# A change to a kernel

A Trainium2 kernel in raw Bass. Each change is traced through the code before it is run; then its result is given, and at the end why.

## The inputs

From the reference program:

~~~python
D_MODEL = 2048
BATCH = 1
SEQ = 256
DEPTH = 2
N_MIXERS = 2
N_RET_LAYERS = (DEPTH + 1) // 2
N_GDN_LAYERS = DEPTH // 2
N_MEM = 256
MIX_WIDTH = 2 * D_MODEL
TOK_WIDTH = 3 * MIX_WIDTH // 4
MEM_WIDTH = MIX_WIDTH - TOK_WIDTH
QK_HEAD_DIM = 128
N_QK_HEADS = TOK_WIDTH // 256
QK_WIDTH = N_QK_HEADS * QK_HEAD_DIM
RET_V_HEAD_DIM = TOK_WIDTH // N_QK_HEADS
GDN_V_HEAD_DIM = 128
N_GDN_V_HEADS = TOK_WIDTH // GDN_V_HEAD_DIM
GDN_GQA = N_GDN_V_HEADS // N_QK_HEADS
MEM_HEADS = 4
MEM_HEAD_DIM = MEM_WIDTH // MEM_HEADS
CONV_WIDTH = 4
CHUNK = 64
ROPE_BASE = 10000.0
CONV_CH = 2 * QK_WIDTH + TOK_WIDTH
RET_COLS = CONV_CH + MEM_WIDTH + MIX_WIDTH
GDN_COLS = RET_COLS + 2 * N_GDN_V_HEADS
DEEPNORM_ALPHA = (2.0 * DEPTH) ** 0.25
DEEPNORM_BETA = (8.0 * DEPTH) ** -0.25
LN_EPS = 1e-5
NORM_EPS = 1e-6
DEPTH_2 = 1
MIX_WIDTH_2 = D_MODEL
POOL_WIDTH = MIX_WIDTH_2 // 2
POOL_WINDOWS = (2, 4, 8, 16)
POOL_GROUP = POOL_WIDTH // len(POOL_WINDOWS)
HGRN_HEAD_DIM = 128
def setup_inputs(seed=0):
    out = dict(first_inputs(seed))
    for name, value in second_inputs(seed + 1).items():
        if name != "x":
            out[name + "_2"] = value
    return out
def setup_inputs(seed=0):
    import zlib
    import numpy as np
    out = dict(_drawn_inputs(seed))
    spreads = {}
    factors = {'ret_norm_g': 8.0,
     'gdn_norm_g': 21.652,
     'pool_b_2': 5.017,
     'mem': 3.738,
     'w_mem_kv': 3.703}
    for name, (base, spread) in spreads.items():
        noise = np.random.default_rng([zlib.crc32(name.encode()), seed]).standard_normal(out[name].shape)
        drawn = base * np.exp(spread * noise) if base else spread * noise
        out[name] = jnp.asarray(drawn.astype(out[name].dtype))
    for name, factor in factors.items():
        out[name] = (out[name] * factor).astype(out[name].dtype)
    return out
~~~

## The kernel

This version passes the check below. Parts that the changes do not touch are left out, as marked.

~~~python
import math
from contextlib import ExitStack
import numpy as np
import concourse.bass as bass
from concourse import mybir
P = 128
SEQ, D = 256, 2048
TT = SEQ // P
MIX = 2 * D
TOK = 3 * MIX // 4
MEMW = MIX - TOK
QKW = TOK // 2
CONV = 2 * QKW + TOK
NVH = TOK // P
COL = 512
KB = 4
# ... lines 17 to 19 left out
BR = GROUPS + MGROUPS
# ... lines 21 to 26 left out
LEVELS = [2 ** i for i in range(7)]
# ... lines 28 to 33 left out
C_ID, C_TRI, C_SAME, C_OWN, C_LV = 0, P, 2 * P, 3 * P, 4 * P
SQ = 8
# ... lines 36 to 53 left out
        size, at = LEVELS[n], C_PAIR + pair_columns(n)
# ... lines 55 to 60 left out
        at = C_DEC + h * 2 * P
# ... lines 62 to 65 left out
        at = C_POOL + n * 3 * P
# ... lines 67 to 72 left out
PHASES = [
# ... lines 74 to 76 left out
    ("ret", GROUPS, [["o0"], ["o1"], ["s0", "ba"], ["s1", "bb"]]),
    ("att0", MGROUPS, [["ba"], ["bb"], ["s0", "o0"], ["s1", "o1"]]),
    ("mem1", 1, turned_fills()),
    ("kv1", 1, [[], [], [], []]),
# ... lines 81 to 90 stand in the diff
    ("hgrn", 2, [
        ["fa", "ga", "d0"] + [f"l{s}" for s in LEVELS[0::2]] + ["o0"],
        ["fb", "gb", "d1"] + [f"l{s}" for s in LEVELS[1::2]] + ["o1"],
        ["ka", "qa", "x", "ba"], ["kb", "qb", "tb", "bb"]]),
    ("pool", 2, [["da"], ["db"], ["ya"], ["yb"]]),
    ("h3", 1, turned_fills()),
    ("mlp", FFG, [["ba"], ["bb"], [], []]),
]
def fill(phase, step, g=0):
    for bank in range(4):
        before = 0
        for name, rounds, steps in PHASES:
            if name == phase and step in steps[bank]:
                return bank, g * len(steps[bank]) + (before + steps[bank].index(step) + 1)
            before += rounds * len(steps[bank])
    raise KeyError((phase, step))
# ... lines 107 to 112 left out
U_GDN = U_KV1 + 4
# ... lines 114 to 121 left out
W_GDN = W_KV1 + 4
# ... lines 123 to 125 left out
B_L1, B_HG, B_MLP = BR, 2 * BR, 2 * BR + 4
def build(nc, x_in, mem_in, pos_in, w_ret, ret_g, w_gdn, conv_w, a_log, dt_bias, gdn_g, w_kv, w_out,
# ... lines 128 to 132 left out
    with ExitStack() as ctx:
# ... lines 134 to 154 left out
        n0, n1 = sb("n0", 1024), sb("n1", 1024)
        zs, br = sb("zs", 1024), sb("br", 1024)
        cb = sb("cb", 4 * (SEQ + 3))
        cv, sq = sb("cv", 1024), sb("sq", 1024)
        kn, vn, st = sb("kn", COL), sb("vn", COL), sb("st", COL)
# ... lines 160 to 165 left out
        ident, tri, same = (cst[:, c:c + P] for c in (C_ID, C_TRI, C_SAME))
        own, place = cst[:, C_OWN:C_OWN + P // SQ], cst[:, C_OWN + P // SQ:C_OWN + P // SQ + SQ]
        near, inv = sb("near", 8 * SQ), sb("inv", 8 * SQ)
        s_inv, s_low, s_val, s_state, s_eps, s_root, s_out, s_tail = (
            scales[:, a:b] for a, b in ((0, 4), (4, 12), (12, 20), (20, 24), (24, 28), (28, 32), (32, 40), (40, 44)))
# ... lines 171 to 175 left out
        accs = [psum(f"acc{p}") for p in range(2)]
        banks = [psum(f"bank{p}") for p in range(2)]
# ... lines 178 to 184 left out
        filled = [sem(f"filled{b}") for b in range(4)]
        emptied = [sem(f"emptied{b}") for b in range(4)]
# ... lines 187 to 269 left out
            def wide(m, w, col):
                for j in range(4):
                    load(m, j,
                         (lambda v: v[:, 0:2, :], w[COL * j:COL * j + 256, ds(col, COL)]),
                         (lambda v: v[:, 2:4, :], w[COL * j + 256:COL * j + COL, ds(col, COL)]))
# ... lines 275 to 321 left out
            def layer(m, w, wo):
                wide_qk(m, w, 0)
                wide(m + 1, w, 2 * QKW)
                wide(m + 2, w, CONV + MEMW)
                with sp.Fori(1, GROUPS) as g:
                    at = 4 * g + (m - 1)
                    wide_qk(at, w, g)
                    wide(at + 1, w, 2 * QKW + COL * g)
                    wide(at + 2, w, CONV + MEMW + COL * g)
                    tall(at + 3, wo, COL * (g - 1))
                m += 3 + 4 * (GROUPS - 1)
                for g in range(MGROUPS):
                    wide(m, w, CONV + COL * g)
                    wide(m + 1, w, CONV + MEMW + TOK + COL * g)
                    m += 2
                for b in range(MGROUPS + 1):
                    tall(m + b, wo, COL * (GROUPS - 1 + b))
# ... lines 339 to 375 left out
        def _(pe):
# ... lines 377 to 425 left out
            def wide(m, pair, taken, added, between=None):
                if not (isinstance(taken, int) and taken == 0):
                    pe.wait_ge(wide_taken, 2 * taken)
                if not (isinstance(added, int) and added <= 0):
                    pe.wait_ge(out_added, 2 * added)
                for j in range(4):
                    sub(m, j, a_hi, a_lo, 4 * j, pair, j == 0, j == 3, between)
            def in_place(phase, step, g=0):
                b, n = fill(phase, step, g)
                pe.wait_ge(emptied[b], n)
# ... lines 436 to 454 left out
            def take(phase, step, g=0):
                b, n = fill(phase, step, g)
                if not (isinstance(n, int) and n == 1):
                    pe.wait_ge(emptied[b], n - 1)
                return bank[b], filled[b]
# ... lines 460 to 489 left out
                def between(q):
                    if q in (0, 1, 3):
                        turn_chunk((1, 2, None, 3)[q])
                    if more:
                        more(q)
# ... lines 495 to 531 left out
            def gdn_gates_turned():
# ... lines 533 to 537 left out
                tr.then_inc(done, 1)
# ... lines 539 to 548 left out
            def gdn_keys(g):
                pe.wait_ge(s["silu_done"], 3 * g + 1)
# ... lines 551 to 553 left out
                for h in range(2):
                    at = COL + h * SEQ
                    tr = pe.transpose(dst[:, h * P:(h + 1) * P], cv[:, at:at + P], ident)
                tr.then_inc(done, 1)
            def pairs(step, g, off):
                dst, done = take("gdn", step, g)
                for t in range(TT):
                    for h in range(2):
                        at = h * SEQ + t * P
                        mm = pe.matmul(dst[:, (2 * t + h) * P:(2 * t + h + 1) * P], cv[:, COL + at:COL + at + P],
                                       cv[:, off + at:off + at + P], start=True, stop=True)
                mm.then_inc(done, 1)
            def gdn_queries(g):
                pe.wait_ge(s["squared"], 2 * g + 2)
                dst, done = take("gdn", "ss", g)
                for n, off in enumerate((COL, 0)):
                    for t in range(TT):
                        for h in range(2):
                            at = off + h * SEQ + t * P
                            c = 4 * n + 2 * t + h
                            mm = pe.matmul(dst[:, c:c + 1], sq[:, at:at + P], ones[:, 0:1], start=True, stop=True)
                mm.then_inc(done, 1)
# ... lines 576 to 579 left out
            def gdn_level_p(g, n):
# ... lines 581 to 587 left out
                for hh in range(4):
# ... lines 589 to 591 left out
                    mm = pe.matmul(dst[:, hh * P:(hh + 1) * P], merged(n)[:, hh * P:(hh + 1) * P], right, start=True, stop=True)
                mm.then_inc(done, 1)
            def gdn_level_n(g, n):
                size = LEVELS[n]
                in_place("gdn", f"p{size}", g)
                dst, done = take("gdn", f"n{size}", g)
                for hh in range(4):
# ... lines 599 to 601 left out
                    mm = pe.matmul(dst[:, hh * P:(hh + 1) * P], pi[:, hh * P:(hh + 1) * P], right, start=True, stop=True)
                mm.then_inc(done, 1)
# ... lines 604 to 619 stand in the diff
                    in_place("gdn", "n64", g)
                    per_head("vn0", g, lambda hh: head(0, xi, hh), n1[:, 0:COL])
                if n == 1:
                    pe.wait_ge(s["tail_ready"], g + 1)
                    in_place("gdn", "kn", g)
                    dst, done = take("gdn", "st", g)
                    for h in range(2):
                        mm = pe.matmul(dst[:, h * SEQ:(h + 1) * SEQ], kn[:, h * P:(h + 1) * P], xi[:, h * SEQ:(h + 1) * SEQ],
                                       start=True, stop=True)
                    mm.then_inc(done, 1)
                    in_place("gdn", "vn0", g)
# ... lines 631 to 644 stand in the diff
                if n == 4:
                    in_place("gdn", "vn1", g)
                    per_head("o1", g, lambda hh: head(1, dt_, hh), vn)
            def att_scores(phase, g):
                pe.wait_ge(s["att_q_turned"], n_att(phase) + g + 1)
                for t in range(TT):
                    dst, done = take(phase, f"s{t}", g)
                    for h in range(2):
                        for k in range(2):
                            c = 2 * h + k
                            mm = pe.matmul(dst[:, h * SEQ:(h + 1) * SEQ], cv[:, c * SEQ + t * P:c * SEQ + (t + 1) * P],
                                           mk[:, (4 * g + c) * SEQ:(4 * g + c + 1) * SEQ], start=k == 0, stop=k == 1)
                    mm.then_inc(done, 1)
            def n_att(phase):
                return 0 if phase == "att0" else MGROUPS
            def att_out(phase, g):
                pe.wait_ge(s["att_p_turned"], n_att(phase) + g + 1)
                for t in range(TT):
                    dst, done = take(phase, f"o{t}", g)
                    for h in range(2):
                        for k in range(2):
                            at = h * COL + k * SEQ + t * P
                            v = k * 1024 + g * COL + h * SEQ
# ... lines 668 to 694 stand in the diff
                body(0, 0, True)
                body(1, 1)
# ... lines 697 to 722 left out
            def gdn_steps(g, q):
# ... lines 724 to 727 left out
                if q == 17:
                    pe.wait_ge(s["silu_done"], 3 * g + 2)
                    pairs("qk", g, 0)
# ... lines 731 to 733 left out
                    gdn_base(g)
                if q in (23, 25, 27, 29):
# ... lines 736 to 743 stand in the diff
                pe.wait_ge(wide_taken, 2 * (W_HG + 4 * g + 1 + n))
                turn_natural("hgrn", (("fa", "fb"), ("qa", "qb"))[n], g, (n0, n1)[n])
            def hgrn_diagonal(g):
                in_place("hgrn", "qa", g)
                in_place("hgrn", "qb", g)
                pe.wait_ge(s["ksc_ready"], g + 1)
                for t in range(TT):
                    dst, done = take("hgrn", f"d{t}", g)
                    for hh in range(4):
                        at = hh * SEQ + t * P
                        mm = pe.matmul(dst[:, hh * P:(hh + 1) * P], lw[:, at:at + P], cv[:, at:at + P], start=True, stop=True)
                    mm.then_inc(done, 1)
            def hgrn_level(g, n):
                pe.wait_ge(s["lev_ready"], 8 * g + n + 1)
                ks, qs = (xi, ui)[n % 2], dn[:, (n % 2) * COL:(n % 2 + 1) * COL]
                dst, done = take("hgrn", "x" if n == 7 else f"l{LEVELS[n]}", g)
                for hh in range(4):
                    c = slice(hh * P, (hh + 1) * P)
                    left = ks[:, hh * SEQ:hh * SEQ + P] if n == 7 else ks[:, c]
                    mm = pe.matmul(dst[:, c], left, qs[:, c], start=True, stop=True)
                mm.then_inc(done, 1)
            def hgrn_turn_back(g):
                in_place("hgrn", "l64", g)
                dst, done = take("hgrn", "tb", g)
                for hh in range(4):
                    at = (2 * hh + 1) * P
                    tr = pe.transpose(dst[:, hh * P:(hh + 1) * P], dt_[:, at:at + P], ident)
                tr.then_inc(done, 1)
            def hgrn_out(g):
# ... lines 773 to 775 left out
                for t in range(TT):
                    dst, done = take("hgrn", f"o{t}", g)
                    for hh in range(4):
# ... lines 779 to 782 left out
                        mm = pe.matmul(to, own, (vn, st)[t][:, at:at + P], start=t == 0, stop=True)
                    mm.then_inc(done, 1)
            def pool_bands(g):
# ... lines 786 to 788 left out
                for n, step in enumerate(("da", "db")):
                    dst, done = take("pool", step, g)
                    band = big[:, 2048 + (2 * g + n) * 384:2048 + (2 * g + n + 1) * 384]
                    for k in range(2):
# ... lines 793 to 795 left out
                        mm = pe.matmul(dst[:, k * SEQ + P:(k + 1) * SEQ], src[:, COL + c:COL + c + P], band[:, 2 * P:384],
                                       start=False, stop=True)
                    mm.then_inc(done, 1)
            def pool_maps(g):
                in_place("pool", "da", g)
                in_place("pool", "db", g)
                for n, step in enumerate(("ya", "yb")):
                    dst, done = take("pool", step, g)
                    for c in range(2):
                        for k in range(2):
                            at = 4096 + ((2 * g + n) * 2 + k) * SEQ + c * P
                            mm = pe.matmul(dst[:, c * SEQ:(c + 1) * SEQ], big[:, at:at + P],
                                           cv[:, (2 * n + k) * SEQ:(2 * n + k + 1) * SEQ], start=k == 0, stop=k == 1)
                    mm.then_inc(done, 1)
            def turn_columns(q):
                if q == 5:
                    pe.wait_ge(s["rows_loaded"], 16 * N_LOADS)
                    for r, rows in enumerate((N_ROWS, 96, 96)):
                        tr = pe.transpose(acc[1][0][:, r * P:r * P + rows], zs[0:rows, r * P:(r + 1) * P], ident[0:rows, 0:rows])
                    tr.then_inc(s["cols_turned"], 1)
# ... lines 816 to 829 left out
            kv_units("kv1", U_KV1, W_KV1, 4 * B_L1, lambda q: turn_mem("mem1", 1, 3) if q == 1 else None, "mem1", 2,
                     lambda c: turn_x("x1", x_sb, 1, c))
            def gate_steps(q):
                if q == 0:
                    in_place("x1", "f6")
                    in_place("x1", "f7")
                    gdn_gates()
                if q == 1:
# ... lines 838 to 847 stand in the diff
                    hgrn_level(g, (q - 8) // 2)
# ... lines 849 to 854 left out
            def beside(n):
                def between(q):
                    for g in range(2):
                        hgrn_steps(g, 8 * (n - 2 - 4 * g) + q)
# ... lines 859 to 894 left out
        def _(act):
# ... lines 896 to 932 left out
            def full(phase, step, g=0):
                b, n = fill(phase, step, g)
                act.wait_ge(filled[b], n)
# ... lines 936 to 1003 left out
            def root(n, dst, src, count, scale):
                act.wait_ge(s["stats"], n)
# ... lines 1006 to 1026 stand in the diff
                            z_out(phase, g, at + 2, pair)
                        steps(g, 24 + q, at, pair)
                    if first:
                        unit(at, first_steps, 2)
# ... lines 1031 to 1038 stand in the diff
                        unit(at + 2, in_z)
                        unit(at + 3, in_out)
# ... lines 1041 to 1051 left out
                def weights(g):
                    if g:
                        act.wait_ge(s["att_p_turned"], n_att(att) + g)
                    for t in range(TT):
                        bk, done = full(att, f"s{t}", g)
                        act.wait_ge(s["mneg"], 2 * (n_att(att) + g) + t + 1)
# ... lines 1058 to 1097 left out
            def is_first(g):
                return isinstance(g, int) and g == 0
            def z_out(phase, g, m, pair):
                if not is_first(g):
                    b, n = fill(phase, "ba", g - 1)
                    act.wait_ge(filled[b], n)
                wide_out(m, pair, ACT.Silu, tiles(zs))
            def ret_steps(g, n, at, pair):
                if n == 10:
                    if not is_first(g):
                        b, c = fill("ret", "s1", g - 1)
                        act.wait_ge(emptied[b], c)
                    decays(g)
                if n == 18:
                    if not is_first(g):
                        b, c = fill("ret", "o1", g - 1)
                        act.wait_ge(filled[b], c)
# ... lines 1115 to 1119 left out
            def first_tap(dst, tile, step, g):
                b, n = fill("gdn", step, g)
                act.wait_ge(filled[b], n)
# ... lines 1123 to 1127 left out
            def silu(buf, n, g):
                c = slice(n * COL, (n + 1) * COL)
                act.activation(buf[:, c], buf[:, c], ACT.Silu).then_inc(s["silu_done"], 1)
# ... lines 1131 to 1145 left out
            def gdn_steps(g, n, at, pair):
                if n == (8 if is_first(g) else 0):
                    if is_first(g):
                        act.wait_ge(s["sums_stored"], 16)
                    else:
# ... lines 1151 to 1157 stand in the diff
                    act.wait_ge(s["rows_here"], 16 * g + 16)
                    for t in range(TT):
                        for hh in range(4):
                            c = slice(t * COL + hh * P, t * COL + (hh + 1) * P)
                            at_g = TT * NVH + t * NVH + hh
                            bias = gates[:, at_g:at_g + 1] if is_first(g) else gates[:, ds(4 * g + at_g, 1)]
# ... lines 1164 to 1166 left out
                if n == 13:
                    act.wait_ge(s["taps_ready"], g + 1)
                    if not is_first(g):
                        b, c = fill("gdn", "qs", g - 1)
                        act.wait_ge(filled[b], c)
                    first_tap(cv, 2, "k", g).then_inc(s["conv_begun"], 1)
                    first_tap(cv, 0, "q", g).then_inc(s["conv_begun"], 1)
                if n == 15:
                    for i, step in ((1, "k"), (0, "q")):
                        b, c = fill("gdn", step, g)
                        act.wait_ge(emptied[b], c)
                        silu(cv, i, g)
                        act.wait_ge(s["silu_done"], 3 * g + 2 - i)
                        c = slice(i * COL, (i + 1) * COL)
                        act.activation(sq[:, c], cv[:, c], ACT.Square).then_inc(s["squared"], 1)
                if n == 17:
                    copy_out("gdn", "kn", g, kn[:, 0:2 * P], lambda b: b[:, 0:2 * P])
                if n == 18:
                    b, c = fill("gdn", "ss", g)
                    act.wait_ge(filled[b], c)
                    act.activation(s_root, bank[b][:, 0:4], ACT.Sqrt, bias=eps_sb[:, 1:2]).then_inc(s["key_root"], 1)
                if n == 18:
                    if not is_first(g):
                        b, c = fill("gdn", "o1", g - 1)
                        act.wait_ge(filled[b], c)
                    wide_out(at + 1, 1 - pair, ACT.Copy, tiles(n1), taken=W_GDN + 3 * g + 1)
                if n == 21:
                    first_tap(sq, 4, "va", g).then_inc(s["conv_begun"], 1)
                    first_tap(sq, 6, "vb", g).then_inc(s["conv_begun"], 1)
# ... lines 1196 to 1203 left out
                if n == 24:
                    for i, step in enumerate(("va", "vb")):
# ... lines 1206 to 1213 stand in the diff
                        to = t * COL + hh * P
                        op = act.activation(n1[:, to:to + P], b[:, hh * P:(hh + 1) * P], ACT.Copy,
                                            scale=s_val[:, 4 * t + hh:4 * t + hh + 1])
                    op.then_inc(done, 1)
                if n == 36:
                    b, done = full("gdn", "vn0", g)
# ... lines 1220 to 1230 left out
                if n == 41:
                    act.wait_ge(s["norms_arg"], g + 1)
                    act.activation(s_out, s_out, ACT.Sqrt).then_inc(s["out_root"], 1)
                if n == 42:
                    act.wait_ge(s["norms_ready"], g + 1)
# ... lines 1236 to 1335 left out
            act.activation(zs[0:n48, 0:SEQ], b[0:n48, 0:SEQ], ACT.Copy).then_inc(emptied[fill("gates", "abt")[0]], 1)
            def gate_steps(q):
# ... lines 1338 to 1348 left out
            def gate_sums(q):
# ... lines 1350 to 1355 left out
                act.activation(sq[0:n48, 0:P], b[0:n48, 0:P], ACT.Copy).then_inc(done, 1)
                act.wait_ge(done, fill("gates", "turned")[1])
# ... lines 1358 to 1364 stand in the diff
            layer_norm(1)
            turned_unit(U_HG, "h2", U_ATT1 + 7, C_MP)
            def hgrn_steps(g, q):
# ... lines 1368 to 1370 left out
                if q == -6:
                    if g == 0:
                        act.wait_ge(s["inverse_rms"], 1)
# ... lines 1374 to 1387 stand in the diff
                        act.activation(bank[to][:, :], dn[:, n * COL:(n + 1) * COL], ACT.Ln).then_inc(filled[to], 1)
                if q == 7 + g:
                    for n, step in enumerate(("qa", "qb")):
                        copy_out("hgrn", step, g, cv[:, n * COL:(n + 1) * COL])
                if q == 10:
                    wide_out(u + 2, 0, ACT.Copy, lambda t: (vn, st)[t][:, :], 0)
                if q == 18:
                    wide_out(u + 3, 1, ACT.Sigmoid, tiles(zs), 0)
                for n in range(8):
                    if q == (8 + 2 * n if n else 9):
# ... lines 1398 to 1400 left out
                        else:
                            for step in ("qa", "qb"):
                                b, c = fill("hgrn", step, g)
                                act.wait_ge(emptied[b], c)
                        act.activation(banks[1][:, :], (sq, br)[n % 2][:, :], ACT.Exp).then_inc(s["lev_exp"], 1)
# ... lines 1406 to 1409 left out
            def beside(n):
                def between(q):
                    for g in range(2):
                        hgrn_steps(g, 8 * (n - 2 - 4 * g) + q)
                return between
            def pool_parts(g):
                act.wait_ge(s["pool_mapped"], g + 1)
                act.activation(a_hi[:, g * KB * SEQ:(g + 1) * KB * SEQ], (sq, br)[g][:, :], ACT.Copy).then_inc(s["pool_hi"], 1)
# ... lines 1418 to 1420 left out
            def in_o0(q):
# ... lines 1422 to 1424 left out
                if q == 6:
                    b, c = fill("hgrn", "o1", 1)
                    act.wait_ge(filled[b], c)
# ... lines 1428 to 1435 left out
            def in_o1(q):
                if q == 2:
                    wide_out(U_P0 + 2, 1, ACT.Copy, tiles(n1), 0)
                if q == 5:
                    b, c = fill("pool", "yb", 0)
                    act.wait_ge(filled[b], c)
# ... lines 1442 to 1486 left out
        def _(dve):
# ... lines 1488 to 1494 left out
            def turned(phase, step, g):
                b, n = fill(phase, step, g)
                dve.wait_ge(filled[b], n)
            def copied(phase, step, g=0):
                b, n = fill(phase, step, g)
                dve.wait_ge(emptied[b], n)
            def a_part(f, phase, count, scale=None):
                b, done = full(phase, f"f{f}")
                dve.wait_ge(a_hi_in, 8 * count + f + 1)
# ... lines 1504 to 1541 left out
            def squares(buf, order):
                return buf.rearrange(f"p ({order} c) -> p b t c", t=TT, b=KB)
# ... lines 1544 to 1553 left out
            def turn_out(phase, g, src, rows=range(4), steps=("ba", "bb")):
                (a, na), (b, nb) = (fill(phase, step, g) for step in steps)
                dst = banks[a // 2][:, :]
                for i in rows:
                    if i == 0:
                        for bk, n in ((a, na), (b, nb)):
                            if not (isinstance(n, int) and n == 1):
                                dve.wait_ge(emptied[bk], n - 1)
                    if i < 3:
                        turn_rows(dst, src, i)
                    else:
# ... lines 1565 to 1570 stand in the diff
                        dve.wait_ge(s["first_tile"], early)
                    else:
# ... lines 1573 to 1582 left out
            def ret_rotate(g, at, pair, first):
# ... lines 1584 to 1604 left out
                turn(lw, cv[:, :]).then_inc(s["qk_turned"], 1)
# ... lines 1606 to 1632 left out
            def ret_end(g, i):
# ... lines 1634 to 1646 left out
                turn_out("ret", g, br)
                b_parts("ret", g, i, ret_scale)
            def ret_scale(k):
# ... lines 1650 to 1656 stand in the diff
                        if tap == 2:
                            dve.wait_ge(s["conv_begun"], begun + i)
                        b, done = full("gdn", step, g)
                        for k in range(2):
                            at, tile = 64 + 8 * tap + first + k, (first + k) % 4
                            y = dst[:, tile * SEQ + shift:(tile + 1) * SEQ]
                            last = stt(out=y, in0=b[:, k * SEQ:(k + 1) * SEQ - shift], scalar=small[:, at:at + 1], in1=y,
                                       op0=MUL, op1=ADD)
                        if not tap:
# ... lines 1666 to 1673 stand in the diff
                    dve.tensor_copy(taps[:, :, 0:2], src[:, :, ds(2 * g, 2)])
                    dve.tensor_copy(taps[:, :, 2:4], src[:, :, ds(2 * g + 12, 2)])
                    last = dve.tensor_copy(taps[:, :, 4:8], src[:, :, ds(4 * g + 24, 4)])
                last.then_inc(s["taps_ready"], 1)
            def gdn_decay(g):
                dve.wait_ge(s["decay_ready"], g + 1)
                tt(by(dt_[:, :], 8), by(dn[:, :], 8), spread(tri, 8), MUL)
            rows = by(inv[:, :], 8)
            own_square = own.unsqueeze(1).unsqueeze(3).to_broadcast([P, 8, P // SQ, SQ])
            def gdn_lower(g):
                ss, ss_done = full("gdn", "ss", g)
                dve.wait_ge(s["key_root"], g + 1)
                dve.reciprocal(s_inv, s_root)
                ts(s_eps, ss[:, 4:8], EPS / QSCALE ** 2, EPS * EPS / QSCALE ** 2, MUL, ADD).then_inc(ss_done, 1)
# ... lines 1688 to 1702 left out
                kk, kk_done = full("gdn", "kk", g)
# ... lines 1704 to 1709 left out
                wide = by(pi[:, :], 8).rearrange("p m (b j) -> p m b j", j=SQ)
# ... lines 1711 to 1720 left out
            def gdn_base(g):
# ... lines 1722 to 1740 left out
                qk, qk_done = full("gdn", "qk", g)
# ... lines 1742 to 1746 left out
            def gdn_mid(g, adds):
                gdn_lower(g)
                dve.tensor_copy(rows, spread(place, 8))
                conv(sq, g, 4 * g + 3, (("va", 4), ("vb", 6)))
                gdn_base(g)
                for n in range(3, 7):
# ... lines 1753 to 1766 stand in the diff
                               in1=per(1, n1, hh), op0=MUL, op1=ADD)
                last.then_inc(done, 1)
            def gdn_sum(g):
                a, a_done = full("gdn", "qs", g)
                tt(by(xi[:, 0:COL], 4), by(a[:, :], 4), small[:, 28:32].unsqueeze(2).to_broadcast([P, 4, P]), MUL).then_inc(a_done, 1)
                dve.drain()
                b, _ = full("gdn", "o1", g)
                tt(b[:, :], b[:, :], xi[:, 0:COL], ADD)
# ... lines 1775 to 1785 stand in the diff
                dve.drain()
                dve.tensor_reduce(small[:, 218:226], by(tmp[:, :], 8), AX.X, ADD).then_inc(s["stats"], 1)
                between()
                dve.wait_ge(s["root_ready"], n + 1)
                dve.reciprocal(small[:, 234:242], small[:, 226:234])
# ... lines 1791 to 1823 left out
            def att_q(n, g, m, w):
                dve.wait_ge(sub_used, 8 * (m + 2 * g) + 8)
                dve.wait_ge(wide_taken, 2 * (w + 2 * g))
                turn(cv, accs[0][:, :]).then_inc(wide_taken, 2)
# ... lines 1828 to 1852 left out
            def ret_layer_body(g, at, pair, first=False):
                if not first:
# ... lines 1855 to 1877 stand in the diff
            def gdn_end(g, i, between):
                gdn_sum(g)
                gdn_out(g)
                between()
# ... lines 1882 to 1886 left out
            def layer(m, w, b0, body, end, att, n_att, beside=lambda j: None):
                body(0, m, 0, True)
                body(1, m + 3, 1)
                with dve.Fori(0, (GROUPS - 2) // 2) as r:
                    for g, pair in ((2 * r + 2, 0), (2 * r + 3, 1)):
                        body(g, 4 * g + (m - 1), pair)
                m += 3 + 4 * (GROUPS - 1)
                w += 3 * GROUPS
                b = b0 + GROUPS
                end(GROUPS - 1, b - 1, lambda: att_q(n_att, 0, m, w))
                att_largest(att, 0)
                att_weights(att, 0)
                att_gate(att, 0, w)
                turn_out(att, 0, br)
                att_q(n_att, 1, m, w)
                att_largest(att, 1)
                att_weights(att, 1)
                b_parts(att, 0, b, held=8)
                m += 4
                add(m, 0, 0, x_sb)
                add(m, 1, 0, x_sb)
                att_gate(att, 1, w)
                add(m, 2, 0, x_sb)
                turn_out(att, 1, br, (0, 1))
                add(m, 3, 0, x_sb)
                turn_out(att, 1, br, (2, 3))
                add(m + 1, 0, 0, x_sb)
                b_parts(att, 1, b + 1, held=12)
                for j in range(1, 4):
                    add(m + 1, j, 0, x_sb)
                m += 2
                def column_stats(j, tiles):
                    dve.drain()
                    for t in tiles:
                        at = 170 + 6 * (4 * t + j)
                        dve.bn_stats(small[:, at:at + 6], x_sb[:, t * D + j * COL:t * D + (j + 1) * COL])
                for j in range(3):
                    add(m, j, 0, x_sb)
                    column_stats(j, range(TT))
                    beside(j)
                for t in range(TT):
                    add(m, 3, 0, x_sb, (t,), 1 + n_att // 2)
                    column_stats(3, (t,))
                beside(3)
                dve.drain()
# ... lines 1932 to 2243 left out
~~~

## The check

Each version is built for the chip and then run in the instruction-level simulator with its race detector on. The run must end, and the outputs must be finite and agree with the reference within bounds. A version can fail by a data race, a semaphore race, a deadlock, NaN or inf, wrong values, a read of memory that it has not written, or a refusal by the build. The simulator fills memory that was never written with NaN and refuses most reads of bytes that still belong to an earlier tile.

## Change 1, to the kernel above

~~~diff
--- before.py
+++ after.py
@@ -81,10 +81,10 @@
     ("x1", 1, turned_fills()),
     ("gates", 1, [["abt", "ab"], ["cum"], ["last"], ["turned"]]),
     ("gdn", GROUPS, [
-        ["q", "kk", "rep"] + [f"p{s}" for s in LEVELS[3:]] + ["vn0", "qs"],
-        ["k", "kn", "ss", "va"] + [f"n{s}" for s in LEVELS[3:]] + ["o0", "o1"],
-        ["qk", "va2", "st", "vn1", "ba"],
-        ["vb", "vb2", "ks", "bb"],
+        ["q", "kk", "rep"] + [f"p{s}" for s in LEVELS[3:]] + ["vn0"],
+        ["k", "kn", "ss", "va"] + [f"n{s}" for s in LEVELS[3:]],
+        ["qk", "va2", "st", "ks", "vn1", "ba"],
+        ["vb", "vb2", "o0", "qs", "o1", "bb"],
     ]),
     ("att1", MGROUPS, [["ba"], ["bb"], ["s0", "o0"], ["s1", "o1"]]),
     ("h2", 1, turned_fills()),
@@ -604,16 +604,17 @@
             def gdn_v(g):
                 pe.wait_ge(wide_taken, 2 * (W_GDN + 3 * g + 2))
                 turn_natural("gdn", ("va", "vb"), g, n1)
-            def gdn_v_back(g, t):
-                pe.wait_ge(s["silu_done"], 3 * g + 3)
-                dst, done = take("gdn", ("va2", "vb2")[t], g)
-                for k in range(4):
-                    tr = pe.transpose(dst[:, k * P:(k + 1) * P], sq[:, k * SEQ + t * P:k * SEQ + (t + 1) * P], ident)
-                tr.then_inc(done, 1)
             def per_head(step, g, lhs, rhs):
                 dst, done = take("gdn", step, g)
                 for hh in range(4):
                     mm = pe.matmul(dst[:, hh * P:(hh + 1) * P], lhs(hh), rhs[:, hh * P:(hh + 1) * P], start=True, stop=True)
+                mm.then_inc(done, 1)
+            def from_state(step, off, g):
+                dst, done = take("gdn", step, g)
+                for h in range(2):
+                    at = off + h * SEQ + P
+                    mm = pe.matmul(dst[:, h * SEQ:(h + 1) * SEQ], cv[:, at:at + P], st[:, h * SEQ:(h + 1) * SEQ],
+                                   start=True, stop=True)
                 mm.then_inc(done, 1)
             def gdn_run(g, n):
                 if n == 0:
@@ -631,14 +632,9 @@
                     per_head("o0", g, lambda hh: head(0, dt_, hh), vn)
                 if n == 2:
                     in_place("gdn", "st", g)
-                    for step, off in (("ks", COL), ("qs", 0)):
-                        dst, done = take("gdn", step, g)
-                        for h in range(2):
-                            at = off + h * SEQ + P
-                            mm = pe.matmul(dst[:, h * SEQ:(h + 1) * SEQ], cv[:, at:at + P], st[:, h * SEQ:(h + 1) * SEQ],
-                                           start=True, stop=True)
-                        mm.then_inc(done, 1)
+                    from_state("ks", COL, g)
                 if n == 3:
+                    from_state("qs", 0, g)
                     in_place("gdn", "ks", g)
                     pe.wait_ge(s["turned_back"], 4 * g + 4)
                     per_head("vn1", g, lambda hh: head(1, ui, hh), xi[:, COL:2 * COL])
@@ -668,27 +664,36 @@
                             mm = pe.matmul(dst[:, h * SEQ:(h + 1) * SEQ], ui[:, at:at + P], mv[:, v:v + SEQ],
                                            start=k == 0, stop=k == 1)
                     mm.then_inc(done, 1)
-            def layer(m, w, b0, steps, phase, att, first_steps, placing, count, last_steps=None):
+            def layer(m, w, b0, steps, phase, att, first_steps, placing, count, last_steps=None, spread_first=False):
+                def begun(g, q):
+                    if spread_first and isinstance(g, int) and g == 0:
+                        at = q - 24
+                        steps(0, 17 + at if at < 14 else 19 + at)
+                    else:
+                        steps(g, q)
                 def body(g, pair, first=False):
                     at = m if first else 4 * g + (m - 1)
                     wq = w + 3 * g
                     b = b0 + g - 1
                     def in_v(q):
                         if not first:
-                            steps(g - 1, 40 + q)
+                            begun(g - 1, 40 + q)
                         steps(g, 8 + q)
                     def in_z(q):
-                        steps(g - 1, 48 + q)
+                        begun(g - 1, 48 + q)
                         steps(g, 16 + q)
                     def in_first_z(q):
-                        steps(g, 16 + 2 * q)
-                        steps(g, 17 + 2 * q)
+                        if spread_first:
+                            begun(g, 24 + q)
+                        else:
+                            steps(g, 16 + 2 * q)
+                            steps(g, 17 + 2 * q)
                     if first:
                         wide_of_new(at, pair, wq - 1, 0, first_steps, placing, count)
                         wide(at + 1, 1 - pair, wq, 4 * b0, in_v)
                         wide(at + 2, pair, wq + 1, 4 * b0, in_first_z)
                     else:
-                        wide(at, pair, wq - 1, 4 * b - 1, lambda q: steps(g - 1, 32 + q))
+                        wide(at, pair, wq - 1, 4 * b - 1, lambda q: begun(g - 1, 32 + q))
                         wide(at + 1, 1 - pair, wq, 4 * b, in_v)
                         wide(at + 2, pair, wq + 1, 0, in_z)
                         tall(at + 3, b, 1 - pair, wq + 3, (phase, g - 1), lambda q: steps(g, 24 + q))
@@ -736,8 +741,6 @@
                     gdn_level_p(g, 3 + (q - 23) // 2)
                 if q in (24, 26, 28, 30):
                     gdn_level_n(g, 3 + (q - 24) // 2)
-                if q in (24, 26):
-                    gdn_v_back(g, (q - 24) // 2)
                 if q in range(33, 38):
                     gdn_run(g, q - 33)
             def hgrn_turn(g, n):
@@ -838,10 +841,12 @@
                     gdn_gates_turned()
                 if q == 5:
                     gdn_sums()
-            layer(U_GDN, W_GDN, B_L1, gdn_steps, "gdn", "att1", gate_steps, "x1", 3)
+            layer(U_GDN, W_GDN, B_L1, gdn_steps, "gdn", "att1", gate_steps, "x1", 3, spread_first=True)
             def hgrn_steps(g, q):
-                if q in (-1, 3):
-                    hgrn_turn(g, (q + 1) // 4)
+                if q == -1:
+                    hgrn_turn(g, 0)
+                if q == 3 + g:
+                    hgrn_turn(g, 1)
                 if q == 6:
                     hgrn_diagonal(g)
                 if q in range(8, 23, 2):
@@ -1006,21 +1011,38 @@
                 act.activation(small[:, dst:dst + count], src, ACT.Sqrt, scale=scale, bias=eps_sb[:, 1:2]).then_inc(s["root_ready"], 1)
             def head_roots(n):
                 root(n, 226, small[:, 218:226], 8, 1.0 / P)
-            def layer(m, w, b0, steps, phase, att, first_steps=None, after=None, last_steps=lambda q: None):
+            def layer(m, w, b0, steps, phase, att, first_steps=None, after=None, last_steps=lambda q: None,
+                      spread_first=False):
+                def first_places(at):
+                    if at < 4:
+                        return (16 + at,)
+                    if at < 16:
+                        return (17 + at,)
+                    if at < 22:
+                        return (19 + at,)
+                    return {22: (41, 42), 23: ()}.get(at, (24 + at,))
                 def body(g, pair, first=False):
                     at = m if first else 4 * g + (m - 1)
                     before = m if isinstance(g, int) and g == 1 else at - 4
+                    def begun(q):
+                        if spread_first and isinstance(g, int) and g == 1:
+                            for n in first_places(q - 24):
+                                steps(0, n, before, 1 - pair)
+                        else:
+                            steps(g - 1, q, before, 1 - pair)
                     def in_qk(q):
                         if isinstance(g, int) and g == 1 and q == 2:
                             z_out(phase, 0, m + 2, 0)
-                        steps(g - 1, 32 + q, before, 1 - pair)
+                        begun(32 + q)
                         steps(g, q, at, pair)
                     def in_v(q):
-                        if not first:
-                            steps(g - 1, 40 + q, before, 1 - pair)
+                        if not first and q != 5:
+                            begun(40 + q)
                         steps(g, 8 + q, at, pair)
+                        if not first and q == 5:
+                            begun(40 + q)
                     def in_z(q):
-                        steps(g - 1, 48 + q, before, 1 - pair)
+                        begun(48 + q)
                         steps(g, 16 + q, at, pair)
                     def in_out(q):
                         if q == 2:
@@ -1031,8 +1053,12 @@
                         unit(at + 1, in_v)
                         for q in range(8):
                             half(at + 2, q)
-                            steps(g, 16 + 2 * q, at, pair)
-                            steps(g, 17 + 2 * q, at, pair)
+                            if spread_first:
+                                for n in first_places(q):
+                                    steps(0, n, at, pair)
+                            else:
+                                steps(g, 16 + 2 * q, at, pair)
+                                steps(g, 17 + 2 * q, at, pair)
                     else:
                         unit(at, in_qk)
                         unit(at + 1, in_v)
@@ -1151,7 +1177,7 @@
                         act.wait_ge(s["decay_ready"], g)
                     src = log_decays[:, ds(4 * g, 4), :].partition_broadcast(P)
                     act.dma_start(cb[:, 0:1024].rearrange("p (t h c) -> p t h c", t=TT, h=4), src).then_inc(s["rows_here"], 16)
-                if n == (11 if is_first(g) else 4):
+                if n == (11 if is_first(g) else 8 if isinstance(g, int) and g == 1 else 4):
                     if not is_first(g):
                         b, c = fill("gdn", "n64", g - 1)
                         act.wait_ge(filled[b], c)
@@ -1206,8 +1232,8 @@
                         b, c = fill("gdn", step, g)
                         act.wait_ge(emptied[b], c)
                     act.activation(sq[:, :], sq[:, :], ACT.Silu).then_inc(s["silu_done"], 1)
-                if n in (27, 29):
-                    t = (n - 27) // 2
+                if n in (31, 32):
+                    t = n - 31
                     act.wait_ge(s["values_scaled"], g + 1)
                     b, done = full("gdn", ("va2", "vb2")[t], g)
                     for hh in range(4):
@@ -1358,7 +1384,7 @@
                 act.dma_start(log_decays.rearrange("t h c -> (t h) c"), sq[0:n48, 0:P]).then_inc(s["sums_stored"], 16)
                 act.wait_ge(s["gate_dve"], 2)
                 act.activation(gates[:, 4 * n48:5 * n48], n1[:, 288:336], ACT.Exp).then_inc(s["gate_step"], 1)
-            layer(U_GDN, W_GDN, B_L1, gdn_steps, "gdn", "att1", gate_steps)
+            layer(U_GDN, W_GDN, B_L1, gdn_steps, "gdn", "att1", gate_steps, spread_first=True)
             act.wait_ge(s["branch_ready"], 2 * BR)
             ln_rows(1)
             ahead(U_HG)
@@ -1374,14 +1400,14 @@
                     wide_out(u, 0, ACT.Copy, tiles(n0), 0)
                 if q == 2:
                     wide_out(u + 1, 1, ACT.Copy, tiles(n1), 0)
-                if q == 3 + 2 * g:
+                if q == 3 + g:
                     for n, step in enumerate(("fa", "fb")):
                         b, _ = full("hgrn", step, g)
                         to, c = fill("hgrn", ("ka", "kb")[n], g)
                         act.wait_ge(emptied[to], c - 1)
                         act.activation(bank[to][:, :], b[:, :], ACT.Sigmoid, scale=-1.0).then_inc(filled[to], 1)
                         act.activation(b[:, :], b[:, :], ACT.Sigmoid).then_inc(s["forget_ready"], 1)
-                if q == 5 + 2 * g:
+                if q == 5 + g:
                     for n, step in enumerate(("ga", "gb")):
                         to, c = fill("hgrn", step, g)
                         act.wait_ge(emptied[to], c - 1)
@@ -1565,6 +1591,20 @@
                         turn_rows(dst, src, i, range(3))
                         turn_rows(dst, src, i, (3,), slice(0, 2)).then_inc(filled[a], 1)
                         turn_rows(dst, src, i, (3,), slice(2, 4)).then_inc(filled[b], 1)
+            def turn_v(g, i):
+                (a, na), (b, nb) = fill("gdn", "va2", g), fill("gdn", "vb2", g)
+                if i == 0:
+                    dve.wait_ge(s["silu_done"], 3 * g + 3)
+                    dve.wait_ge(emptied[a], na - 1)
+                    dve.wait_ge(emptied[b], nb - 1)
+                def square(j, tiles):
+                    return dve.transpose(squares(banks[a // 2], "t b")[32 * j:32 * (j + 1), :, tiles, 32 * i:32 * (i + 1)],
+                                         squares(sq, "b t")[32 * i:32 * (i + 1), :, tiles, 32 * j:32 * (j + 1)])
+                for j in range(4 if i < 3 else 3):
+                    square(j, slice(0, TT))
+                if i == 3:
+                    square(3, slice(0, 1)).then_inc(filled[a], 1)
+                    square(3, slice(1, 2)).then_inc(filled[b], 1)
             def add(m, j, pair, dst, tiles=range(TT), early=0):
                 for t in tiles:
                     if early and t == 0:
@@ -1650,7 +1690,7 @@
                 return small[:, 104 + k:105 + k]
             def per(t, buf, hh):
                 return buf[:, t * COL + hh * P:t * COL + (hh + 1) * P]
-            def conv(dst, g, begun, tiles):
+            def conv(dst, g, begun, tiles, between=lambda tap: None):
                 for tap in (2, 1, 0):
                     shift = 3 - tap
                     for i, (step, first) in enumerate(tiles):
@@ -1666,8 +1706,10 @@
                             last.then_inc(done, 1)
                     if tap:
                         dve.drain()
+                        between(tap)
             def gdn_group(g):
                 dve.tensor_copy(by(small[:, 0:48], 12), by(gates[:, :], 12)[:, :, ds(4 * g, 4)])
+            def gdn_taps(g):
                 for half in range(2):
                     taps = by(small[:, 64 + 16 * half:80 + 16 * half], 2)
                     src = by(cols[:, P * (1 + half):P * (1 + half) + 96], 2)
@@ -1753,14 +1795,20 @@
                     gdn_level_p(g, n)
                     if n >= 4:
                         adds(n - 4)
+                    if n < 5:
+                        turn_v(g, 2 * n - 6)
                     gdn_level_n(g, n)
+                    if n < 5:
+                        turn_v(g, 2 * n - 5)
                 adds(3)
                 copied("gdn", "vn0", g)
                 b, _ = full("gdn", "vn0", g)
                 tt(by(xi[:, 0:COL], 4), by(b[:, :], 4), s_tail.unsqueeze(2).to_broadcast([P, 4, P]), MUL).then_inc(s["tail_ready"], 1)
+            def gdn_gate(g):
                 b, _ = full("gdn", "o0", g)
                 dve.wait_ge(wide_taken, 2 * (W_GDN + 3 * g + 3))
                 tt(br[:, 0:COL], b[:, :], zs[:, 0:COL], MUL).then_inc(s["gated"], 1)
+            def gdn_state(g):
                 b, done = full("gdn", "ks", g)
                 for hh in range(4):
                     last = stt(out=per(1, xi, hh), in0=b[:, hh * P:(hh + 1) * P], scalar=s_state[:, hh:hh + 1],
@@ -1775,11 +1823,16 @@
                 dve.drain()
                 tt(br[:, COL:], b[:, :], zs[:, COL:], MUL).then_inc(s["gated"], 1)
             def gdn_out(g):
+                gdn_norms(g, 2)
+                gdn_norms(g, 1)
+            def gdn_norms(g, part):
+                if part == 1:
+                    dve.wait_ge(s["out_root"], g + 1)
+                    dve.reciprocal(s_out, s_out).then_inc(s["norms_ready"], 1)
+                    return
                 dve.wait_ge(s["out_squares"], 2 * g + 2)
                 stt(out=s_out.rearrange("p (n v) -> p n v", v=2), in0=small[:, 218:226].rearrange("p (n v) -> p n v", v=2), scalar=1.0 / P,
                     in1=s_eps.unsqueeze(2).to_broadcast([P, 4, 2]), op0=MUL, op1=ADD).then_inc(s["norms_arg"], 1)
-                dve.wait_ge(s["out_root"], g + 1)
-                dve.reciprocal(s_out, s_out).then_inc(s["norms_ready"], 1)
             def head_norm(src, tmp, n, between):
                 dve.drain()
                 tt(tmp[:, :], src[:, 0:1024], src[:, 0:1024], MUL)
@@ -1855,23 +1908,43 @@
                     ret_end(g - 1, g - 1)
                 ret_mid(g, at, pair, first, (lambda j: None) if first else (lambda j: add(at + 3, j, 1 - pair, x_sb)))
             def gdn_layer_body(g, at, pair, first=False):
-                if not first:
+                def queries_and_keys(rows):
+                    turn_out("gdn", g, accs[pair], rows, steps=("q", "k"))
+                second = isinstance(g, int) and g == 1
+                if second:
+                    gdn_taps(g)
+                elif not first:
                     gdn_sum(g - 1)
-                gdn_group(g)
-                if not first:
+                if not second:
+                    gdn_group(g)
+                    gdn_taps(g)
+                if not first and not second:
                     gdn_decay(g)
                     gdn_out(g - 1)
                 dve.wait_ge(sub_used, 8 * at + 8)
                 dve.wait_ge(wide_taken, 2 * (W_GDN + 3 * g))
-                turn_out("gdn", g, accs[pair], steps=("q", "k"))
+                queries_and_keys((0, 1))
+                if second:
+                    gdn_gate(g - 1)
+                queries_and_keys((2, 3))
                 dve.drain().then_inc(wide_taken, 2)
                 if first:
                     gdn_decay(g)
-                conv(cv, g, 4 * g + 1, (("k", 2), ("q", 0)))
+                if second:
+                    gdn_state(g - 1)
+                    gdn_sum(g - 1)
+                    gdn_group(g)
+                    conv(cv, g, 4 * g + 1, (("k", 2), ("q", 0)), lambda tap: gdn_norms(g - 1, tap))
+                    gdn_decay(g)
+                else:
+                    conv(cv, g, 4 * g + 1, (("k", 2), ("q", 0)))
                 if not first:
                     gdn_turn(g - 1)
                     b_parts("gdn", g - 1, B_L1 + g - 1, gdn_scale)
                 gdn_mid(g, (lambda j: None) if first else (lambda j: add(at + 3, j, 1 - pair, x_sb)))
+                if not first:
+                    gdn_gate(g)
+                    gdn_state(g)
             def gdn_turn(g):
                 dve.wait_ge(s["branch_ready"], B_L1 + g + 1)
                 turn_out("gdn", g, br)
~~~

### Trace

1. Hunks in order.
- `PHASES`: in `gdn`, `qs`, `o0` and `o1` go to bank 3 and `ks` to bank 2.
- PE: `gdn_v_back` is removed; `from_state` splits `ks` (run 2) from `qs` (run 3).
- PE `layer`: `begun` re-times group 0 when `spread_first` is set.
- PE `hgrn_turn(g, 1)` moves to `3 + g`.
- ACT `layer`: `first_places`, and `in_v` swaps order at q = 5.
- ACT: group 1 decays move to step 8, value scaling to 31/32, hgrn steps to `3 + g` and `5 + g`.
- DVE: `turn_v` writes `va2`/`vb2`. `conv` gains `between`. `gdn_group`, `gdn_out` and the end of `gdn_mid` are split, and the body is reordered for g = 1.

2. Does the issue order on each bank match its list? Bank 2 gets qk (PE 17), va2 (DVE), st (run 1), ks (run 2), vn1 (run 3), ba. Bank 3 gets vb, vb2 (DVE), o0 (run 1), qs (run 3), o1 (run 4), bb. Bank 0 ends at vn0 and bank 1 at n64. All four follow the lists, and `fill` derives every count from them.

3. `turn_v` layout. The removed transposes took `sq[k*SEQ + t*P]` to columns `k*P` of bank 2+t. The new view `"t b"` puts (b,t,c) at t*512+b*128+c of `banks[1]`; `"b t"` reads b*256+t*128+c. Block (i, j) goes from partitions 32i, columns 32j to partitions 32j, columns 32i. These agree. Calls: n=3 gives i=0 and 1, n=4 gives 2 and 3. For i=3, j runs 0..2, then j=3 for t=0 and t=1, so all 16 blocks are covered. The increments sit on the last write of each bank, and VectorE is strict FIFO.

4. Which waits left with `gdn_v_back`? `silu_done` 3g+3 and the take's `emptied` n-1. `turn_v(g, 0)` has all of them: `emptied[a]`, `na - 1` (qk emptied) and `emptied[b]`, `nb - 1` (vb emptied). A later write of `sq` is ACT step 15 of g+1, behind `emptied` of q/k, which DVE increments later in its own order. The reads are ordered before it.

5. Legality: DVE writes fp32 blocks of 32 into PSUM from an SBUF source, the operation `turn_out` performs in the other buffers. PE meanwhile works in banks 0 and 1, so no bank × quadrant is shared.

6. PE timing for group 0. Body 0: `begun(0, 24+q)` gives 17..24. Body 1: at 8..13 gives 25..30, at 14 and 15 give 33 and 34, at 16..18 give 35..37. Levels 23..30 and runs 33..37 are all met; 31 and 32 carry nothing printed. Step 16 is skipped; lines 724 to 727 and 731 to 733 are left out, so whether a step stands there is not visible.

7. ACT timing for group 0: 16..19, 21..24 in body 0; then 25..32, 35..40, (41, 42), none, 48 onward. Printed steps 17, 18, 21, 24, 31, 32, 36, 41, 42 are all present. Steps 20, 33, 34 and 43 to 47 are skipped, and no printed step uses them.

8. Can body 1 stall in a cycle? DVE: `gdn_mid(0)` waits for vn0 copied, ACT step 36, which is at=17, `in_v` q=1. ACT reaches it through steps(1, 0..8). Step 0 waits `decay_ready` 1, given in body 0. Step 8 waits filled n64 of group 0, PE step 30 at at=13, earlier. Left at step 4 it would wait in q=4, before PE's q=5, hence the move. DVE then does taps, rows 0 and 1 (vn0 and n64 emptied already), and `gdn_gate(0)`. That needs `zs`, taken by `z_out` in `in_qk` q=2. No edge turns back.

9. Does qs wait for something behind itself? `take("qs")` needs o0 emptied. Its read by DVE is `gdn_gate(0)`, issued before any wait on ks or qs. The increment of `emptied` for o0 is in lines 1220 to 1230, left out. Formerly o1 needed the same emptying one run later; now it must also come before vn1. If ACT handled vn1 first, this would deadlock, but no printed line shows that order. It stays the principal uncertainty.

10. `take("o1")` needs qs emptied, which is the first operation of `gdn_sum`. In body 1 that follows `gdn_state(0)`; in later bodies `gdn_sum(g-1)` is the first DVE operation after `gdn_state`, and for the last group `gdn_end` begins with it. `gdn_sum` then asks for o1 only after its emptying increment. No cycle.

11. The new `between`. Tap 2 waits `conv_begun` 5 and 6, from ACT step 13 of group 1 at q=5; group 0's step 40 now comes after it. Then `gdn_norms(0, 2)` waits `out_squares` 2, increments `norms_arg`, ACT 41 roots, `gdn_norms(0, 1)` after tap 1 waits `out_root` 1 and gives `norms_ready`, and ACT 42 goes on at q=6. Without the swap ACT would also not be held, as step 40 does not wait on the conv. `emptied` for k and q comes at tap 0, wanted by ACT 15 at q=7. The chain runs forward.

12. Overwrites. `cv` by step 13 waits filled qs; ks was issued earlier and PE matmuls complete in order. `n1` by step 18 waits filled o1, after vn1, which sits behind `in_place ks`, so DVE's read of `n1` in `gdn_state` is over. `dt_` is rewritten by `gdn_decay(1)` after `gdn_sum(0)` saw o1 filled. `small[:, 28:32]` is read by `gdn_sum(0)` before `gdn_group(1)`. Early `gdn_taps(1)` touches only 64:96, whose group 0 readers ended with both convs; ACT's next read waits `taps_ready` 2. `zs` is replaced only after ba of group 0 is filled.

13. Values: ACT 31/32 needs va2/vb2 filled after DVE's level 4, which rests on PE step 26. PE 33 for group 0 is at=14 and ACT 32 is at=15, one half ahead; ACT is already allowed to run that far on printed pairs such as PE 33 with ACT 36. The exact wait of run 0 is left out.

14. hgrn, g=1: ACT 4 fills ka/kb, PE 4 takes qa/qb in the same banks after they are emptied, ACT 6 fills ga/gb, ACT 8 copies qa/qb. Order per bank is unchanged, and the distance between ACT and PE shrinks from two to none. For g=0 nothing moves.

15. Weighing: no printed line yields a race, a wrong block or a cycle. The riskiest new access is qs in bank 3 behind o0, closed by `pe.wait_ge(emptied[b], n - 1)` and the early `gdn_gate(g - 1)`, with a residual deadlock risk in ACT's unseen order and the skipped PE step 16. The forecast is a pass.

Verdict before the run: it passes the check (chance of passing: 75 in 100).

### Result

The version failed with a data race.

~~~text
RaceCondition: Single-core race (core 0)
READ(n1) without proper synchronization with prior op WRITE(n1) which is Activation instruction #526, but this READ is only synchronized with Activation instructions through #525.
Prior Instruction I-12669 : ACT Activation wait:S[filled2]>=27 out=[dt.float32@n1_set:[[1024, 128], [1, 128]]] in=[dt.float32@bank1_set:[[1024, 128], [1, 128]], 0, dt.float32@scales_set+12:[[48, 128], [1, 1]], 0] func=ActivationFunctionType.Copy 
Current Instruction I-5660 :  PE Matmult wait:S[emptied0]>=25 out=[dt.float32@bank0_set:[[1024, 128], [1, 128]]] in=[dt.float32@n1_set:[[1024, 128], [1, 128]], dt.float32@big_set+3072:[[6144, 128], [1, 128]]] start_tensor_calc=True stop_tensor_calc=True tile_size=(128, 128) tile_position=(0, 0) 
~~~

## Trying a fix

The ACT write waits `filled2>=27`, fill `va2` of group 0, and is the first value scaling into `n1`. The PE read waits `emptied0>=25`, the take of `vn0`, fill 26 of group 0 (both counts allow four fills per bank in left-out phases, likely). Run 0 waits only for `n64` and `p64` emptied, neither printed as following that scaling; formerly the weight halves PE consumed likely ordered it. Now `begun` puts PE 33 at place 14, and `first_places` puts ACT 31 there too, after its half, so ACT is known only through #525. Trace step 13 noticed the closeness but excused it. Run 0 needs `va2` emptied: an explicit wait holds for every group, unlike moving steps. `gdn_state` reads the other half behind `copied("gdn", "vn0", g)`, ACT step 36.

~~~diff
--- before.py
+++ after.py
@@ -620,4 +620,5 @@
                 if n == 0:
                     in_place("gdn", "n64", g)
+                    in_place("gdn", "va2", g)
                     per_head("vn0", g, lambda hh: head(0, xi, hh), n1[:, 0:COL])
                 if n == 1:
~~~

The count for `va2` is raised by the last scaling of its four heads, so PE reads `n1` after all of them. ACT 31 needs `values_scaled` and DVE's `turn_v`, which rests on PE step 26, before run 0. PE 34 already depends through `tail_ready` on ACT 36, later still, so no new cycle appears. The next raise of `emptied[2]` follows `st`, after this wait. A second fault in the moved hgrn steps or left-out lines may still show. Chance of passing: 77 in 100.

The patched version failed with a data race.

~~~text
RaceCondition: Single-core race (core 0)
WRITE(bank0) without proper synchronization with prior op READ(bank0) which is DVE instruction #851, but this WRITE is only synchronized with DVE instructions through #845.
Prior Instruction I-16064 : DVE TensorTensor wait:S[filled0]>=26 out=[dt.float32@big_set+3072:[[6144, 128], [1, 512]]] in=[dt.float32@bank0_set:[[1024, 128], [1, 512]], dt.float32@scales_set+40:[[48, 128], [1, 4], [0, 128]]] op=AluOpType.mult  update:S[tail_ready]++1
Current Instruction I-16075 : DVE StreamTranspose wait:S[emptied1]>=25 out=[dt.float32@bank0_set:[[1024, 32], [128, 8], [1, 32]]] in=[dt.float32@acc1_set:[[1024, 32], [128, 4], [512, 2], [1, 32]]] 
~~~

### A second try, on top of the first

The first race is gone; another shows that it hid. The read is the `tail_ready` product on `vn0` of group 0, DVE #851; the write is `turn_out` for `q` of group 1, into bank 0. Its `emptied` counts give `vn0` emptied, which ACT 36 raises, and `n64` emptied (bank 1, 25). Neither covers the DVE read, so DVE is known only through #845. The list's `qs` formerly followed `vn0`, and `gdn_sum`, which drains, came first; for `second` both have gone. A drain there restores the order. Bank 3 has the same shape: `gdn_gate` reads `o0` without raising its count, and `qs` now follows `o0` ahead of the `ks` wait. Whether left-out ACT lines order it is not visible; behind that wait it follows `gdn_state`, hence `gdn_gate`.

~~~diff
--- before.py
+++ after.py
@@ -636,6 +636,6 @@
                     from_state("ks", COL, g)
                 if n == 3:
+                    in_place("gdn", "ks", g)
                     from_state("qs", 0, g)
-                    in_place("gdn", "ks", g)
                     pe.wait_ge(s["turned_back"], 4 * g + 4)
                     per_head("vn1", g, lambda hh: head(1, ui, hh), xi[:, COL:2 * COL])
@@ -1914,4 +1914,5 @@
                 second = isinstance(g, int) and g == 1
                 if second:
+                    dve.drain()
                     gdn_taps(g)
                 elif not first:
~~~

The drain stands between the read of `vn0` and the transposes into bank 0; later groups keep the drain in `gdn_sum`. Moving `qs` one line changes no count: bank 3 still takes `o0`, `qs`, `o1`. DVE needs `qs` only in `gdn_sum`, after `gdn_state` has emptied `ks`, so no cycle arises. The remaining risk is another unordered reuse in group 1, such as `dt_` after the late `gdn_decay`, or in the hgrn steps. Chance of passing: 70 in 100.

The patched version passed the check.

The pass confirms the patch as a whole; no hunk of the second try ran alone, and the patched version was not run on a chip. The `va2` wait and the drain cure the two reported faults. Moving `qs` behind the `ks` wait rests on a guess at left-out ACT lines: no run reported a race on `o0`. It may order more than needed, and gives up issuing `qs` before `gdn_state` has finished.

## Why change 1 failed

The rule for `n1` is in the Trainium skill's architecture page: engines are independent and synchronize only through semaphores. A wait therefore has to reach the value copies' own `op.then_inc(done, 1)`, or something after it. The next bank 2 wait, `take("gdn", "st", g)`, comes in run 1, too late. Before the change the copies stood at steps 27 and 29, likely ahead of ACT work whose increment PE inherited. A chip could multiply by values not yet scaled, so it could be harmed too.

The second rule: an `emptied` count speaks only for the accesses that are ordered before its increment. ACT's copy of `vn0` posts it, and DVE's own read of that bank does not. Before the change `qs` was the last fill of bank 0, its reader in `gdn_sum` posted `a_done`, and the drain there preceded `turn_out`. This read and the later write both stand in VectorE's one strict first-in, first-out queue, the read first. The pass shows that the check accepts the order with the drain; no run here shows that a chip would lose that read without it.

The trace in hindsight. Step 13 went wrong. It held the exact pair, PE 33 and ACT 31/32, and closed it with "The exact wait of run 0 is left out". The listing prints `in_place("gdn", "n64", g)` and `per_head("vn0", ...)`. Neither the distance of one half between ACT 32 and PE 33 nor the other permitted pairs that it cited are evidence of order.

Step 4 listed the waits inside the removed `gdn_v_back` and checked `sq`, but not the consumer of the copied values. Step 12 checked overwrites of `n1`, not its first read after the delayed write.

Step 8 closed rows 0 and 1 with "vn0 and n64 emptied already". That count covers ACT's copy of `vn0`, while DVE's `tail_ready` product reads the same bank and posts no `emptied`. Step 2 checked the order of the fills, not which readers each count covers. Step 15 ranked `qs` as the riskiest access; the runs reported `n1` and bank 0 instead. Its sentence "no printed line yields a race, a wrong block or a cycle" was false: the printed waits of run 0 leave the value copies uncovered, and the printed waits of `turn_out` leave the `tail_ready` product uncovered.

To carry over. When a change delays a producer on one engine, find each reader on other engines and require a wait reaching that producer's own increment or one ordered after it; an earlier increment of the same engine, which may have covered it in the old order, need not cover it in the new one. When a change makes another fill the last of a bank, check that each reader of that fill is ordered before the next writer, by a wait or, as here on one engine, by a drain, and not only the reader that posts the count.
